# A change to a kernel

A Trainium2 kernel in raw Bass. Each change is traced through the code before it is run; then its result is given, and at the end why.

## The inputs

From the reference program:

~~~python
D_MODEL = 1024
BATCH = 1
SEQ = 256
DEPTH = 1
A_HEADS = 8
A_HEAD_DIM = 64
A_WIDTH = A_HEADS * A_HEAD_DIM
MOBA_BLOCK = 256
MOBA_TOPK = 3
MOBA_Q_CHUNK = 32
REL_BUCKETS = 32
REL_MAX_DIST = 128
B_HEADS = 8
B_HEAD_DIM = 64
B_WIDTH = B_HEADS * B_HEAD_DIM
DECAY_LORA = 64
AAA_LORA = 64
GATE_LORA = 160
GN_EPS = 64e-5
COL_A = 3 * A_WIDTH
COL_B = 3 * B_WIDTH + DECAY_LORA + AAA_LORA + GATE_LORA
COL_G = 2 * D_MODEL
TOTAL_IN = COL_A + COL_B + COL_G
PEER_HEADS = 8
PEER_NKEYS = 128
PEER_EXPERTS = PEER_NKEYS * PEER_NKEYS
PEER_TOPK = 16
PEER_QDIM = 256
PEER_HALF = PEER_QDIM // 2
PEER_CHUNK = 128
RMS_EPS = 1e-6
NEG = -1e30
kernel_name = 'moba_rwkv7_peer_hybrid'
_drawn_inputs = setup_inputs
def setup_inputs(seed: int = 0) -> dict:
    key = jax.random.key(seed)
    ks = jax.random.split(key, 26)
    f32 = jnp.float32
    L = DEPTH
    def nrm(k, shape, scale):
        return jax.random.normal(k, shape, f32) * scale
    ratio = jnp.arange(B_WIDTH, dtype=f32) / (B_WIDTH - 1)
    return {
        'x': nrm(ks[0], (BATCH, SEQ, D_MODEL), 1.0),
        'norm1_g': 1.0 + nrm(ks[1], (L, D_MODEL), 0.02),
        'w_in': nrm(ks[2], (L, D_MODEL, TOTAL_IN), D_MODEL ** -0.5),
        'rwkv_mu': jax.random.uniform(ks[3], (L, COL_B), f32),
        'w0': (-6.5 + 5.0 * ratio ** 0.85)[None, :] + nrm(ks[4], (L, B_WIDTH), 0.1),
        'w_lora_up': nrm(ks[5], (L, DECAY_LORA, B_WIDTH), 0.1),
        'a0': nrm(ks[6], (L, B_WIDTH), 0.1),
        'a_lora_up': nrm(ks[7], (L, AAA_LORA, B_WIDTH), AAA_LORA ** -0.5),
        'g_lora_up': nrm(ks[8], (L, GATE_LORA, B_WIDTH), GATE_LORA ** -0.5),
        'k_k': 0.85 + nrm(ks[9], (L, B_WIDTH), 0.05),
        'k_a': 1.0 + nrm(ks[10], (L, B_WIDTH), 0.05),
        'r_k': nrm(ks[11], (L, B_HEADS, B_HEAD_DIM), 0.1),
        'lnx_g': 1.0 + nrm(ks[12], (L, B_WIDTH), 0.02),
        'lnx_b': nrm(ks[13], (L, B_WIDTH), 0.02),
        'w_proj_a': nrm(ks[14], (L, A_WIDTH, D_MODEL), A_WIDTH ** -0.5),
        'w_proj_b': nrm(ks[15], (L, B_WIDTH, D_MODEL), B_WIDTH ** -0.5),
        'w_out': nrm(ks[16], (L, D_MODEL, D_MODEL), D_MODEL ** -0.5),
        'norm2_g': 1.0 + nrm(ks[17], (L, D_MODEL), 0.02),
        'peer_wq': nrm(ks[18], (L, D_MODEL, PEER_HEADS * PEER_QDIM), D_MODEL ** -0.5),
        'peer_subkeys': nrm(ks[19], (L, PEER_HEADS, 2, PEER_NKEYS, PEER_HALF), PEER_HALF ** -0.5),
        'peer_u': nrm(ks[20], (L, PEER_EXPERTS, D_MODEL), D_MODEL ** -0.5),
        'peer_v': nrm(ks[21], (L, PEER_EXPERTS, D_MODEL), 0.5),
        'rel_bias': nrm(ks[22], (A_HEADS, REL_BUCKETS), 0.5),
        'normf_g': 1.0 + nrm(ks[23], (D_MODEL,), 0.02),
    }
def setup_inputs(seed=0):
    import zlib
    import numpy as np
    out = dict(_drawn_inputs(seed))
    spreads = {}
    factors = {'lnx_g': 2.976, 'lnx_b': 2.873, 'normf_g': 2.902}
    for name, (base, spread) in spreads.items():
        noise = np.random.default_rng([zlib.crc32(name.encode()), seed]).standard_normal(out[name].shape)
        drawn = base * np.exp(spread * noise) if base else spread * noise
        out[name] = jnp.asarray(drawn.astype(out[name].dtype))
    for name, factor in factors.items():
        out[name] = (out[name] * factor).astype(out[name].dtype)
    return out
~~~

## The kernel

This version passes the check below. Parts that the changes do not touch are left out, as marked.

~~~python
import math
from contextlib import ExitStack
import concourse.bass as bass
from concourse import mybir
F32 = mybir.dt.float32
F32R = mybir.dt.float32r
BF16 = mybir.dt.bfloat16
U32 = mybir.dt.uint32
ALU = mybir.AluOpType
ACT = mybir.ActivationFunctionType
AX_X = mybir.AxisListType.X
P = 128
T = 256
NT = T // P
D = 1024
KT = D // P
HEADS = 8
HD = 64
W = HEADS * HD
CT = W // P
LORA = 64
GLORA = 160
NB_R = 16
NB_IN = 28
NB_GATE = 16
NKEYS = 128
TOPK = 16
RMS_EPS = 1e-6
GN_EPS = 64e-5
NEG = -1e30
LOWEST = -3.0e38
RAW = 4
HALF = NKEYS // 2
PICKS_AT = 12
V_N1, V_N2 = 0, 8
V_W0, V_A0, V_KK, V_KA, V_RK, V_LG, V_LB = 16, 20, 24, 28, 32, 36, 40
V_MU = 44
NMIX = 15
NVEC = V_MU + NMIX
C_ID, C_ONE, C_BLK, C_IOTA, C_M4, C_NM1, C_NM1T, C_LV = 0, 128, 256, 384, 512, 1024, 1152, 1280
LEVELS = [2, 4, 8, 16, 32, 64]
NCONST = C_LV + 128 * len(LEVELS)
def block_program(nc, x, w_in, w_proj, w_out, w_q, u_t, v_t, vecs, gain_row, lora_wa, lora_g, rel_bias_t, bucket_onehot,
                  consts, subkeys_t, out):
    with ExitStack() as ctx:
        def sb(name, shape, dt=F32):
            return ctx.enter_context(nc.sbuf_tensor(name, shape, dt))
        def sem(name):
            return ctx.enter_context(nc.semaphore(name))
        arena_at = -(-nc.sbuf_base // 32) * 32
        arena = sb("arena", [P, P * T])
        xT = sb("xT", [P, KT, T])
        xh = sb("xh", [P, KT, T], F32R)
        xl = sb("xl", [P, KT, T], F32R)
# ... lines 55 to 59 left out
        vec = sb("vec", [P, NVEC])
# ... lines 61 to 65 left out
        gt = sb("gt", [P, T])
        small = sb("small", [P, 96])
        rms = small[:, 56:60]
        kk_scale, gn_scale = small[:, 64:80], small[:, 80:96]
        PS = ctx.enter_context(nc.psum_tensor("PS", [P, 8, 512], F32))
        bias_dram = nc.dram_tensor("bias_rows", [HEADS, 512], F32, kind="Internal").ap()
        ident = con[:, C_ID:C_ID + P]
        ones = con[:, C_ONE:C_ONE + P]
# ... lines 74 to 80 left out
        def area(a, n, *shape):
            v = arena[:, a:a + n]
            if len(shape) == 2:
                return v.rearrange("p (a b) -> p a b", b=shape[1])
            if len(shape) == 3:
                return v.rearrange("p (a b c) -> p a b c", b=shape[1], c=shape[2])
            return v
        gates = area(0, 4096, 16, T)
        oh = nc.alloc_sbuf_tensor_at("oh", [P, KT, T], F32R, offset=arena_at + 4 * 4096)
        ol = nc.alloc_sbuf_tensor_at("ol", [P, KT, T], F32R, offset=arena_at + 4 * 6144)
# ... lines 91 to 93 left out
        sq = area(R0 + 10240, 2048, KT, T)
        xn = area(R0 + 15360, 2048, KT, T)
        q0, k0, v0 = NB_R, NB_R + CT, NB_R + 2 * CT
# ... lines 97 to 107 left out
        def slot(n):
            return area(R0 + 1024 * n, 1024, CT, T)
        gB, bonus, bh, kh, vtok = slot(0), slot(1), slot(4), slot(5), area(R0 + 6144, 1024, NT, W)
        KR = area(R0 + 2048, 2048, CT, 2, T)
# ... lines 112 to 115 left out
        E = area(R0 + 12288, CT * 2 * 129, CT, 2, 129)
# ... lines 117 to 120 left out
        X = area(R0 + 16384, 2048, 16, P)
        XT = area(R0 + 18432, 2048, 16, P)
# ... lines 123 to 125 left out
        ST = area(R0 + 24064, 256, CT, HD)
# ... lines 127 to 129 left out
        qT = area(16384, 4096, 16, T)
        subk = area(20480, 2048, 16, P)
        S = area(22528, 4096, 2, 16, P)
# ... lines 133 to 144 left out
        def query_reversed(a):
            return a.rearrange("p (n t) -> p n t", t=P)[:, :, ::-1]
        def bcast4(a):
            return con[:, a:a + P].unsqueeze(1).to_broadcast([P, 4, P])
        landed = [sem(f"unit_landed{j}") for j in range(RAW)]
        hi_made = sem("hi_made")
        lo_dve = sem("lo_made_by_vector")
        lo_pool = sem("lo_made_by_gpsimd")
        unit_done = sem("unit_multiplied")
        act_evac = sem("act_evacuated")
        dve_evac = sem("dve_evacuated")
# ... lines 156 to 161 left out
        sq_made, ss_made, rms_ps, scaled = sem("sq_made"), sem("ss_made"), sem("rms_spread"), sem("scaled")
        xh_made, xl_dve, xl_pool = sem("xh_made"), sem("xl_made_by_vector"), sem("xl_made_by_gpsimd")
        inv_made, root_made = sem("inverse_made"), sem("root_made")
# ... lines 165 to 180 left out
        p1_ps, p1_sb, x_ps, x_sb = sem("p1_ps"), sem("p1_sb"), sem("x_ps"), sem("x_sb")
        g_ps, g_sb, sk_ps, sk_sb, st_ps, st_sb = (sem("g_ps"), sem("g_sb"), sem("sk_ps"), sem("sk_sb"), sem("st_ps"),
                                                  sem("st_sb"))
        o_ps, o_sb, mu_ps, cen_sb, var_ps, ob_made = (sem("o_ps"), sem("o_sb"), sem("mu_ps"), sem("cen_sb"),
                                                      sem("var_ps"), sem("ob_made"))
        y_made, h_made = sem("y_made"), sem("h_made")
        subk_in, score_ps, score_sb = sem("subk_in"), sem("score_ps"), sem("score_sb")
        shift_made, exp_made, picks_made, picks_ps, picks_sb = (sem("shift_made"), sem("exp_made"), sem("picks_made"),
                                                                sem("picks_ps"), sem("picks_sb"))
        hot_made = sem("hot_made")
        hot_ps = sem("gates_made")
        gates_used = sem("gates_used")
        coef_made = sem("coef_made")
# ... lines 194 to 197 left out
        U_PROJ = NB_IN + NB_GATE
        U_OUT = U_PROJ + KT
        U_Q = U_OUT + KT
        U_U = U_Q + 2 * HEADS
        U_V = U_U + NKEYS
        block = ctx.enter_context(nc.Block())
        @block.sync
        def _(sp):
            def load(src, j):
                sp.dma_start(raw[:, j, :], src).then_inc(landed[j], 16)
            sp.dma_start(con[:, 0:C_M4], consts[:, 0:C_M4]).then_inc(const_in, 16)
            for n in range(NT):
                sp.dma_start(xin[:, n, :], x[P * n:P * n + P, :]).then_inc(x_in, 16)
            sp.dma_start(vec[:], vecs).then_inc(const_in, 16)
            for j in range(RAW):
                load(w_in[j], j)
# ... lines 214 to 246 left out
            with sp.Fori(1, 4) as i:
                for j in range(RAW):
                    sp.wait_ge(unit_done, 4 * i + (U_Q + j - 3))
                    load(w_q[4 * i + j], j)
            for j in range(RAW):
                sp.wait_ge(unit_done, U_U + j - 3)
                load(u_t[j], j)
            with sp.Fori(1, 32) as i:
                for j in range(RAW):
                    sp.wait_ge(unit_done, 4 * i + (U_U + j - 3))
                    load(u_t[4 * i + j], j)
            for j in range(RAW):
                sp.wait_ge(unit_done, U_V + j - 3)
                load(v_t[j], j)
            sp.wait_ge(coef_made, HALF + 2)
            sp.dma_start(gain_all, gain_row.to_broadcast([P, D])).then_inc(gain_in, 16)
            with sp.Fori(1, 32) as i:
                for j in range(RAW):
                    sp.wait_ge(unit_done, 4 * i + (U_V + j - 3))
                    load(v_t[4 * i + j], j)
            for n in range(4):
                sp.wait_ge(fin_sb, n + 1)
                sp.dma_start(out.rearrange("(n p) d -> n p d", p=P)[n // 2, :, 512 * (n % 2):512 * (n % 2) + 512],
                             result[:, n // 2, 512 * (n % 2):512 * (n % 2) + 512]).then_inc(stored, 16)
            sp.wait_ge(stored, 64)
        @block.tensor
        def _(pe):
            mm = nc.tensor.matmul
            LO_DVE_SKIP = U_OUT + 4 - NB_R
            def splits_ready(g, lo_sem, lo_count):
                pe.wait_ge(hi_made, g + 1)
                pe.wait_ge(lo_sem, lo_count)
            def product(ps, s, mh, ml, k0=0, k1=KT, tile_ready=None):
                for k in range(k0, k1):
                    if tile_ready:
                        tile_ready(k)
                    c = slice(P * k, P * k + P)
                    mm(ps, hi[:, s, c], mh[:, k, :], start=(k == k0), stop=False)
                    mm(ps, hi[:, s, c], ml[:, k, :], start=False, stop=False)
                    last = mm(ps, lo[:, s, c], mh[:, k, :], start=False, stop=(k == k1 - 1))
                return last
            def spread_rms(n):
                pe.wait_ge(root_made, n + 1)
                for t in range(NT):
                    last = mm(PS[:, 2, P * t:P * t + P], rms[:, t:t + 1].to_broadcast([P, P]), ident, start=True,
                              stop=True)
                last.then_inc(rms_ps, 1)
            def low_part_made(n):
                def wait(k):
                    if k < XL_POOL:
                        pe.wait_ge(xl_pool, XL_POOL * n + k + 1)
                    else:
                        pe.wait_ge(xl_dve, (KT - XL_POOL) * n + k - XL_POOL + 1)
                return wait
            pe.sem_inc(act_evac, 2)
            pe.sem_inc(hot_ps, 2)
            pe.wait_ge(x_in, 32)
            pe.wait_ge(const_in, 32)
            for b in range(4):
                for c in range(4):
                    k, n = 2 * b + c // 2, c % 2
                    last = nc.tensor.transpose(PS[:, 4 + b, P * c:P * c + P], xin[:, n, P * k:P * k + P], ident)
                last.then_inc(xt_ps, 1)
            spread_rms(0)
            def first_unit(i, j, tile_ready=None):
                splits_ready(4 * i + j, lo_dve, 4 * i + (j + 1))
                pe.wait_ge(act_evac, 4 * i + (j + 1))
                product(PS[:, j % 2, 0:T], j, xh, xl, tile_ready=tile_ready).then_inc(unit_done, 1)
            first_unit(0, 0, low_part_made(0))
            pe.wait_ge(lora_in, 80)
# ... lines 317 to 323 left out
            def in_unit(i, j):
                splits_ready(4 * i + j, lo_pool, 4 * i + (j + 1 - NB_R))
                pe.wait_ge(act_evac, 4 * i + (j + 1))
                product(PS[:, j % 2, 0:T], j, xh, xl).then_inc(unit_done, 1)
            def units(*gs):
                for g in gs:
                    in_unit(g // 4, g % 4)
# ... lines 331 to 344 left out
            def head_sums(bank, src):
                for n in range(NT):
                    for c in range(CT):
                        a = 8 * n + 2 * c
                        last = mm(PS[:, bank, a:a + 2], src[:, c, P * n:P * n + P], head_cols, start=True, stop=True)
                return last
            def spread_heads(bank, scale):
                for c in range(CT):
                    for n in range(NT):
                        a = 8 * n + 2 * c
                        b = T * (c % 2) + P * n
                        last = mm(PS[:, bank + c // 2, b:b + P], scale[:, HD * a:HD * a + P], ident, start=True,
                                  stop=True)
                return last
# ... lines 359 to 504 left out
            pe.wait_ge(gn_wide, 1)
            spread_heads(5, osb_flat).then_inc(gn_ps, 1)
            units(43)
            evacs = U_PROJ
            pe.wait_ge(act_evac, 2 + evacs)
            for g in range(U_PROJ, U_OUT):
                splits_ready(g, lo_pool, g + 1 - NB_R)
                if g >= U_PROJ + 2:
                    pe.wait_ge(dve_evac, g - U_PROJ - 1)
                product(PS[:, g % 2, 0:T], g % 4, oh, ol, 0, 4)
                pe.wait_ge(ob_made, 1)
                product(PS[:, g % 2, T:2 * T], g % 4, oh, ol, 4, 8).then_inc(unit_done, 1)
            def sum_squares(k):
                pe.wait_ge(sq_made, k + 1)
                for t in range(NT):
                    last = mm(PS[:, 2 + t, 0:1], sq[:, k, P * t:P * t + P], ones[:, 0:1], start=(k == 0),
                              stop=(k == KT - 1))
                return last
            for g in range(U_OUT, U_Q):
                splits_ready(g, *((lo_pool, g + 1 - NB_R) if g < U_OUT + 4 else (lo_dve, g + 1 - LO_DVE_SKIP)))
                if g >= U_OUT + 2:
                    pe.wait_ge(h_made, g - U_OUT - 1)
                else:
                    pe.wait_ge(dve_evac, g - U_PROJ - 1)
                product(PS[:, g % 2, 0:T], g % 4, xh, xl,
                        tile_ready=(lambda k: pe.wait_ge(y_made, k + 1)) if g == U_OUT else None
                        ).then_inc(unit_done, 1)
                if g >= U_OUT + 2:
                    sum_squares(g - U_OUT - 2)
            sum_squares(KT - 2)
            sum_squares(KT - 1).then_inc(ss_made, 1)
            spread_rms(1)
            def query_unit(i, j, tile_ready=None):
                splits_ready(4 * i + (U_Q + j), lo_dve, 4 * i + (U_Q + j + 1 - LO_DVE_SKIP))
                pe.wait_ge(act_evac, 4 * i + (U_PROJ + j + 1))
                product(PS[:, j % 2, 0:T], j, xh, xl, tile_ready=tile_ready).then_inc(unit_done, 1)
            for j in range(4):
                query_unit(0, j, None if j else low_part_made(1))
            with pe.Fori(1, 4) as i:
                for j in range(4):
                    query_unit(i, j)
            evacs += U_U - U_Q
            pe.wait_ge(act_evac, evacs + 2)
            pe.wait_ge(subk_in, 16)
            for m in range(8):
                n, q = m // 4, m % 4
                if m >= 4:
                    pe.wait_ge(score_sb, m - 3)
                for u in range(4 * q, 4 * q + 4):
                    last = mm(PS[:, 4 + m % 4, P * (u % 4):P * (u % 4) + P], qT[:, u, P * n:P * n + P], subk[:, u, :],
                              start=True, stop=True)
                last.then_inc(score_ps, 1)
            def expert_unit(i, j):
                splits_ready(4 * i + (U_U + j), lo_pool, 4 * i + (U_OUT + 4 - NB_R + j + 1))
                product(PS[:, U_BANKS[j], 0:T], j, xh, xl).then_inc(unit_done, 1)
            def gated_unit(i, j):
                n = 4 * i + (j - HALF)
                expert_unit(i, j)
                pe.wait_ge(hot_made, n + 1)
                pe.wait_ge(gates_used, n + 1)
                for k in range(4):
                    last = mm(PS[:, 2 + j % 2, P * k:P * k + P], oh1[:, j % 2, k, :], oh2[:, j % 2, k, :],
                              start=True, stop=True)
                last.then_inc(hot_ps, 1)
            pe.wait_ge(score_sb, 8)
            for j in range(4):
                expert_unit(0, j)
            with pe.Fori(1, PICKS_AT + 1) as i:
                for j in range(4):
                    pe.wait_ge(act_evac, 4 * i + (evacs + 2 + j - 3))
                    expert_unit(i, j)
            pe.wait_ge(picks_made, 1)
# ... lines 577 to 580 left out
            with pe.Fori(PICKS_AT + 1, HALF // 4) as i:
                for j in range(4):
                    pe.wait_ge(act_evac, 4 * i + (evacs + 2 + j - 3))
                    expert_unit(i, j)
            pe.wait_ge(picks_sb, 3)
            for j in range(4):
                pe.wait_ge(act_evac, evacs + 2 + HALF + j - 3)
                gated_unit(HALF // 4, j)
            with pe.Fori(HALF // 4 + 1, NKEYS // 4) as i:
# ... lines 590 to 592 left out
            evacs += NKEYS
            pe.wait_ge(act_evac, evacs + 2)
            pe.wait_ge(gates_used, HALF + 2)
            pe.wait_ge(zero_made, 1)
# ... lines 597 to 602 left out
            with pe.Fori(0, NKEYS // 4) as i:
                for j in range(4):
# ... lines 605 to 607 left out
                    for b in range(4):
# ... lines 609 to 613 left out
                        last = mm(o, gh[:, j, t], lo[:, j, c], start=False, stop=False, skip_group_check=True)
                    last.then_inc(unit_done, 1)
            for b in range(4):
                mm(PS[:, b, :], zeros[:, 0:P], zeros, start=False, stop=True,
                   skip_group_check=True).then_inc(acc_done, 1)
        @block.scalar
        def _(act):
            def make_hi(G, j):
                act.wait_ge(landed[j], 16 * G + 16)
                nc.scalar.copy(hi[:, j, :], raw[:, j, :]).then_inc(hi_made, 1)
            def next_hi(G, j):
                make_hi(G if j < 2 else G + 1, (j + 2) % 4)
            def rms_root(n):
                act.wait_ge(inv_made, n + 1)
                nc.scalar.activation(rms[:, 0:2], rms[:, 0:2], ACT.Sqrt).then_inc(root_made, 1)
            def operand_high(n):
                for k in range(KT):
                    act.wait_ge(scaled, KT * n + k + 1)
                    nc.scalar.copy(xh[:, k, :], xn[:, k, :]).then_inc(xh_made, 1)
            nc.scalar.preload_act_table(ACT.Sqrt)
            act.wait_ge(x_in, 32)
            for n in range(NT):
                nc.scalar.activation(sq.rearrange("p a b -> p (a b)")[:, D * n:D * n + D], xin[:, n, :], ACT.Square,
                                     accum_out=rms[:, n:n + 1]).then_inc(ss_made, 1)
            make_hi(0, 0)
            rms_root(0)
            operand_high(0)
            make_hi(0, 1)
            def in_evac(i, j):
                next_hi(i, j)
                act.wait_ge(unit_done, 4 * i + (j + 1))
                nc.scalar.copy(pT[:, 4 * i + j, :], PS[:, j % 2, 0:T]).then_inc(act_evac, 1)
            def gate_evac(*gs):
                for g in gs:
                    next_hi(g // 4, g % 4)
                    act.wait_ge(unit_done, g + 1)
                    nc.scalar.activation(gates[:, (g - NB_IN - 4) % NB_GATE, :], PS[:, g % 2, 0:T],
                                         ACT.Sigmoid).then_inc(act_evac, 1)
            in_evac(0, 0)
            act.wait_ge(rows_ps, 1)
            nc.scalar.copy(rowsb[0:HEADS, :], PS[0:HEADS, 3, :]).then_inc(rows_sb, 1)
            for j in range(1, 4):
                in_evac(0, j)
# ... lines 657 to 693 left out
            for n in range(NT):
                act.wait_ge(vA_ps, n + 1)
                nc.scalar.copy(vtokA[:, n, :], PS[:, 4 + n, :]).then_inc(vA_sb, 1)
            gate_evac(28, 29, 30, 31)
            for n, dst in enumerate((vtok[:, 0, :], vtok[:, 1, :], tokk, tokb)):
                act.wait_ge(tok_ps, n + 1)
                nc.scalar.copy(dst, PS[:, (6, 7, 2, 3)[n], :]).then_inc(tok_sb, 1)
            act.wait_ge(sc_max, 2)
            for h in range(HEADS):
# ... lines 703 to 705 left out
            for h in range(HEADS):
                act.wait_ge(pt_ps, h + 1)
                nc.scalar.copy(PT01[:, h, :], PS[:, h % 4, 0:T]).then_inc(pt_sb, 1)
                nc.scalar.copy(PT2[:, h, :], PS[:, h % 4, T:T + P]).then_inc(pt_sb, 1)
            gate_evac(32, 33, 34)
            for n in range(4 * len(LEVELS) - 4):
                act.wait_ge(flip_ps, n + 1)
                q = n % 4
                nc.scalar.copy(XT[:, 4 * q:4 * q + 4, :].rearrange("p a b -> p (a b)"), PS[:, q, :]).then_inc(flip_sb, 1)
            gate_evac(*range(35, 42))
            act.wait_ge(gn_inv, 1)
            nc.scalar.activation(gn_scale, gn_scale, ACT.Sqrt).then_inc(gn_root, 1)
            gate_evac(42, 43)
            for g in range(U_PROJ, U_Q):
                next_hi(g // 4, g % 4)
            nc.scalar.preload_act_table(ACT.Sqrt)
            rms_root(1)
            operand_high(1)
            with act.Fori(0, 4) as i:
                for j in range(4):
                    next_hi(i + U_Q // 4, j)
                    act.wait_ge(unit_done, 4 * i + (U_Q + j + 1))
                    nc.scalar.copy(qT[:, 4 * i + j, :], PS[:, j % 2, 0:T]).then_inc(act_evac, 1)
            for m in range(8):
                act.wait_ge(score_ps, m + 1)
                nc.scalar.copy(S[:, m // 4, 4 * (m % 4):4 * (m % 4) + 4, :].rearrange("p a b -> p (a b)"),
                               PS[:, 4 + m % 4, :]).then_inc(score_sb, 1)
            nc.scalar.preload_act_table(ACT.Gelu)
            with act.Fori(0, PICKS_AT) as i:
                for j in range(4):
                    next_hi(i + U_U // 4, j)
                    act.wait_ge(unit_done, 4 * i + (U_U + j + 1))
                    nc.scalar.activation(coef[:, 4 * i + j, :], PS[:, U_BANKS[j], 0:T], ACT.Gelu).then_inc(act_evac, 1)
            act.wait_ge(shift_made, 2)
            nc.scalar.activation(bvs, bvs, ACT.Exp).then_inc(exp_made, 1)
            nc.scalar.preload_act_table(ACT.Gelu)
            with act.Fori(PICKS_AT, HALF // 4) as i:
                for j in range(4):
                    next_hi(i + U_U // 4, j)
                    act.wait_ge(unit_done, 4 * i + (U_U + j + 1))
                    nc.scalar.activation(coef[:, 4 * i + j, :], PS[:, U_BANKS[j], 0:T], ACT.Gelu).then_inc(act_evac, 1)
            with act.Fori(HALF // 4, NKEYS // 4) as i:
                for j in range(4):
                    next_hi(i + U_U // 4, j)
                    act.wait_ge(unit_done, 4 * i + (U_U + j + 1))
                    h = PS[:, U_BANKS[j], 0:T]
                    nc.scalar.activation(h, h, ACT.Gelu).then_inc(act_evac, 1)
            def make_gh(i, j):
                act.wait_ge(unit_done, 4 * i + (U_V + j - 3))
                nc.scalar.copy(gh[:, j % 4, :], coef[:, 4 * i + j, :]).then_inc(gh_made, 1)
            act.wait_ge(coef_made, HALF + 2)
            make_gh(0, 0)
# ... lines 758 to 776 left out
        def _(pool):
            def make_lo(i, j):
                pool.wait_ge(hi_made, 4 * i + (j + 1))
                nc.gpsimd.tensor_tensor(lo[:, j, :], raw[:, j, :], hi[:, j, :].bitcast(F32),
                                        ALU.subtract).then_inc(lo_pool, 1)
            def operand_low(n):
                for k in range(XL_POOL):
                    pool.wait_ge(xh_made, KT * n + k + 1)
                    nc.gpsimd.tensor_tensor(xl[:, k, :], xn[:, k, :], xh[:, k, :].bitcast(F32),
                                            ALU.subtract).then_inc(xl_pool, 1)
            operand_low(0)
            with pool.Fori(NB_R // 4, NB_IN // 4 + 1) as i:
                for j in range(4):
                    make_lo(i, j)
            pool.wait_ge(mask_in, 16)
            for q in range(2):
                pool.wait_ge(mat_sb, 4 * q + 4)
                nc.gpsimd.tensor_tensor(XT[:, 4 * q:4 * q + 4, :], mats[:, 4 * q:4 * q + 4, 2, :], bcast4(C_NM1T),
                                        ALU.mult).then_inc(xt_masked, 1)
                pool.wait_ge(xt_masked, q + 1)
                nc.gpsimd.tensor_tensor(XT[:, 4 * q:4 * q + 4, :], XT[:, 4 * q:4 * q + 4, :], bcast4(C_ID),
                                        ALU.add).then_inc(xt_made, 1)
            with pool.Fori(NB_IN // 4 + 1, U_OUT // 4 + 1) as i:
                for j in range(4):
                    make_lo(i, j)
            operand_low(1)
            with pool.Fori(0, NKEYS // 4) as i:
                for j in range(4):
                    make_lo(i + U_U // 4, j)
        @block.vector
        def _(dve):
            steps = [0]
            def link(ins):
                steps[0] += 1
                ins.then_inc(dve_step, 1)
                dve.wait_ge(dve_step, steps[0])
            V = nc.vector
            def make_lo(g, j):
                dve.wait_ge(hi_made, g)
                V.tensor_tensor(lo[:, j, :], raw[:, j, :], hi[:, j, :].bitcast(F32),
                                ALU.subtract).then_inc(lo_dve, 1)
            def per_channel(a):
                return vec[:, a:a + 1]
            def rms_inverse(dst, src, inv):
                link(V.tensor_scalar(dst, src, 1.0 / D, RMS_EPS, ALU.mult, ALU.add))
                V.reciprocal(dst, dst).then_inc(inv, 1)
            def rms_scale(n, gain):
                dve.wait_ge(rms_ps, n + 1)
                for k in range(KT):
                    V.scalar_tensor_tensor(out=xn[:, k, :], in0=xT[:, k, :], scalar=per_channel(gain + k),
                                           in1=PS[:, 2, 0:T], op0=ALU.mult, op1=ALU.mult).then_inc(scaled, 1)
                for k in range(XL_POOL, KT):
                    dve.wait_ge(xh_made, KT * n + k + 1)
                    V.tensor_tensor(xl[:, k, :], xn[:, k, :], xh[:, k, :].bitcast(F32), ALU.subtract).then_inc(xl_dve, 1)
            V.memset(relb[0:64, :], NEG).then_inc(dve_step, 1)
            steps[0] += 1
            for b in range(4):
                dve.wait_ge(xt_ps, b + 1)
                V.tensor_copy(xT[:, 2 * b:2 * b + 2, :], PS[:, 4 + b, :].rearrange("p (a b) -> p a b", a=2)
                              ).then_inc(xt_sb, 1)
            dve.wait_ge(ss_made, NT)
            rms_inverse(rms[:, 0:2], rms[:, 0:2], inv_made)
            make_lo(1, 0)
            dve.wait_ge(xt_sb, 4)
            rms_scale(0, V_N1)
            for j in range(1, 4):
                make_lo(j + 1, j)
            with dve.Fori(1, NB_R // 4) as i:
                for j in range(4):
                    make_lo(4 * i + (j + 1), j)
            dve.wait_ge(act_evac, 2 + NB_R)
            m15 = pT[:, 0:NMIX, :]
            V.tensor_tensor(mix[:, :, 1:T], m15[:, :, 0:T - 1], m15[:, :, 1:T], ALU.subtract)
# ... lines 850 to 854 left out
            def split_out(dst0, src):
                link(V.tensor_copy(oh[:, dst0[0]:dst0[1], :], src))
                return V.tensor_tensor(ol[:, dst0[0]:dst0[1], :], src, oh[:, dst0[0]:dst0[1], :].bitcast(F32),
                                       ALU.subtract)
# ... lines 859 to 927 left out
            def bank4(b):
                return PS[:, b, :].rearrange("p (a b) -> p a b", a=4)
# ... lines 930 to 992 left out
            V.tensor_copy(osb_flat.rearrange("p (a b) -> p a b", b=HD),
                          gn_scale.unsqueeze(2).to_broadcast([P, 16, HD])).then_inc(gn_wide, 1)
            dve.wait_ge(gn_ps, 1)
            for b in range(2):
                last = V.tensor_tensor(ocen[:, 2 * b:2 * b + 2, :], ocen[:, 2 * b:2 * b + 2, :],
                                       PS[:, 5 + b, :].rearrange("p (a b) -> p a b", a=2), ALU.mult)
            link(last)
            link(V.tensor_tensor(ocen, ocen, bonus, ALU.add))
            split_out((4, 8), ocen).then_inc(ob_made, 1)
            ya, yb = xn[:, 0, :], xn[:, 1, :]
            dve.wait_ge(act_evac, 2 + U_PROJ)
            for g in range(U_PROJ, U_OUT):
                k = g - U_PROJ
                dve.wait_ge(unit_done, g + 1)
                V.tensor_tensor(ya, PS[:, g % 2, 0:T], gates[:, k, :], ALU.mult)
                last = V.tensor_tensor(yb, PS[:, g % 2, T:2 * T], gates[:, KT + k, :], ALU.mult)
                last.then_inc(dve_evac, 1)
                dve.wait_ge(dve_evac, k + 1)
                link(V.tensor_tensor(ya, ya, yb, ALU.add))
                link(V.tensor_copy(xh[:, k, :], ya))
                V.tensor_tensor(xl[:, k, :], ya, xh[:, k, :].bitcast(F32), ALU.subtract).then_inc(y_made, 1)
                dve.wait_ge(y_made, k + 1)
            for g in range(U_OUT, U_Q):
                if g >= U_OUT + 2:
                    make_lo(g + 3, (g + 2) % 4)
                k = g - U_OUT
                dve.wait_ge(unit_done, g + 1)
                V.tensor_tensor(xT[:, k, :], xT[:, k, :], PS[:, g % 2, 0:T], ALU.add).then_inc(h_made, 1)
                dve.wait_ge(h_made, k + 1)
                V.tensor_tensor(sq[:, k, :], xT[:, k, :], xT[:, k, :], ALU.mult).then_inc(sq_made, 1)
            dve.wait_ge(ss_made, NT + 1)
            rms_inverse(rms[:, 0:2].unsqueeze(2), PS[:, 2:4, 0:1], inv_made)
            rms_scale(1, V_N2)
            for j in (2, 3):
                make_lo(U_Q + j + 1, j)
            with dve.Fori(1, 4) as i:
                for j in range(4):
                    make_lo(4 * i + (U_Q + j + 1), j)
            for n in range(NT):
                dve.wait_ge(score_sb, 8)
                def top16(values, vals, idx):
                    N = len(values)
                    for u in range(N):
                        last = V.max(vals[u][:, 0:8], values[u])
                    link(last)
                    for u in range(N):
                        last = V.max_index(idx[u][:, 0:8], vals[u][:, 0:8], values[u])
                    link(last)
                    for u in range(N):
                        last = V.match_replace(values[u], vals[u][:, 0:8], values[u], LOWEST)
                    link(last)
                    for u in range(N):
                        last = V.max(vals[u][:, 8:16], values[u])
                    link(last)
                    for u in range(N):
                        last = V.max_index(idx[u][:, 8:16], vals[u][:, 8:16], values[u])
                    link(last)
# ... lines 1050 to 1091 left out
            def one_hots(i, j):
                dve.wait_ge(hot_ps, 4 * i + (j + 1))
                for k in range(4):
                    t = 16 * i + (4 * j + k)
                    V.tensor_scalar(oh1[:, j % 2, k, :], iota_ps, i1T[:, bass.ds(t, 1)], gT[:, bass.ds(t, 1)],
                                    ALU.is_equal, ALU.mult)
                V.tensor_tensor(oh2[:, j % 2], iota_ps.unsqueeze(1).to_broadcast([P, 4, P]),
                                i2T[:, bass.ds(16 * i + 4 * j, 4)].unsqueeze(2).to_broadcast([P, 4, P]),
                                ALU.is_equal).then_inc(hot_made, 1)
            def coefficients(i, j):
                n = 4 * i + j
                dve.wait_ge(hot_ps, n + 3)
                dve.wait_ge(coef_made, n + 2)
                c = coef[:, :, bass.ds(4 * n, 4)]
                V.tensor_tensor(c, PS[:, 2 + j % 2, :].rearrange("p (t k) -> p k t", t=4), c,
                                ALU.mult).then_inc(gates_used, 1)
                dve.wait_ge(act_evac, n + (2 + U_PROJ + 16 + HALF + 1))
                dve.wait_ge(gates_used, n + 3)
                c = coef[:, n + HALF, :]
                V.tensor_tensor(c, PS[:, U_BANKS[j], 0:T], c, ALU.mult).then_inc(coef_made, 1)
# ... lines 1112 to 1125 left out
            with dve.Fori(0, NKEYS // 4) as i:
                for j in range(4):
                    dve.wait_ge(gh_made, 4 * i + (j + 1))
                    V.tensor_tensor(gl[:, j, :], coef[:, 4 * i + j, :], gh[:, j, :].bitcast(F32),
                                    ALU.subtract).then_inc(gl_made, 1)
                    make_lo(4 * i + (U_V + j + 1), j)
            dve.wait_ge(gain_in, 16)
# ... lines 1133 to 1140 left out
                h = slice(512 * (b % 2), 512 * (b % 2) + 512)
                V.scalar_tensor_tensor(out=result[:, b // 2, h], in0=PS[:, b, :], scalar=rms[:, b // 2 * 2:b // 2 * 2 + 1],
                                       in1=gain_all[:, h], op0=ALU.mult, op1=ALU.mult).then_inc(fin_sb, 1)
XL_POOL = 5
S_BANKS = [6, 7, 2, 3]
U_BANKS = [0, 1, 4, 5]
REL_ROW = 1
BIAS_OUT, BIAS_IN = 5, 8
def chunk_head(m):
    return m // 8, HD * (m % 8 // 4), m % 4
def shape_constants(np):
    r = np.arange(P)
    c = np.zeros((P, NCONST), np.float32)
# ... lines 1154 to 1160 left out
    def lower_left(n):
        t, s = r[:, None], r[None, :]
        return (t // (2 * n) == s // (2 * n)) & (t // n % 2 == 1) & (s // n % 2 == 0)
# ... lines 1164 to 1179 left out
def kernel(**inputs):
# ... lines 1181 to 1185 left out
    def units(w):
        n = w.shape[1] // P
        return _np.ascontiguousarray(w.reshape(KT, P, n, P).transpose(2, 1, 0, 3)).reshape(n, P, D)
    def cols(a):
        return a.reshape(-1, P).T
# ... lines 1191 to 1222 left out
    for name, a in arrays.items():
        a = _np.ascontiguousarray(a)
        sent[f"in_{name}"] = a
        args.append(nc.dram_tensor(f"in_{name}", a.shape, _mybir.dt.from_np(a.dtype), kind="ExternalInput").ap())
    args.append(nc.dram_tensor("out_0", (T, D), F32, kind="ExternalOutput").ap())
# ... lines 1228 to 1231 left out
~~~

## The check

Each version is built for the chip and then run in the instruction-level simulator with its race detector on. The run must end, and the outputs must be finite and agree with the reference within bounds. A version can fail by a data race, a semaphore race, a deadlock, NaN or inf, wrong values, a read of memory that it has not written, or a refusal by the build. The simulator fills memory that was never written with NaN and refuses most reads of bytes that still belong to an earlier tile. The race detector takes semaphore waits and drains, with what follows from them, as order. Queue order serves between TensorE's matmuls and transposes, except in the row-tile case below; on another engine it does not order a compute instruction's write after an earlier compute instruction's read, whatever the distance. It also counts as data races, when nothing orders them, two engines on one PSUM bank and 32-partition quadrant, reads included; two matmuls from different row tiles of one tiling mode into one bank and quadrant; and two Pool instructions in which different Q7 cores both read or both write the same 16 partitions, the cores being counted from each operand's start partition. A wait on an engine's compute instruction covers its earlier compute instructions. Most reads of SBUF or PSUM bytes last written under another tensor's name are refused, padding included.

## Change 1, to the kernel above

~~~diff
--- before.py
+++ after.py
@@ -184,6 +184,9 @@
         o_ps, o_sb, mu_ps, cen_sb, var_ps, ob_made = (sem("o_ps"), sem("o_sb"), sem("mu_ps"), sem("cen_sb"),
                                                       sem("var_ps"), sem("ob_made"))
         y_made, h_made = sem("y_made"), sem("h_made")
+        ysum_made, yh_made = sem("gated_sum_made"), sem("y_high_made")
+        qh_made, ql_made, h_kept, sums_made = (sem("query_high_made"), sem("query_low_made"), sem("h_kept"),
+                                               sem("square_sums_made"))
         subk_in, score_ps, score_sb = sem("subk_in"), sem("score_ps"), sem("score_sb")
         shift_made, exp_made, picks_made, picks_ps, picks_sb = (sem("shift_made"), sem("exp_made"), sem("picks_made"),
                                                                 sem("picks_ps"), sem("picks_sb"))
@@ -272,7 +275,7 @@
         @block.tensor
         def _(pe):
             mm = nc.tensor.matmul
-            LO_DVE_SKIP = U_OUT + 4 - NB_R
+            LO_DVE_SKIP = U_Q - NB_R
             def splits_ready(g, lo_sem, lo_count):
                 pe.wait_ge(hi_made, g + 1)
                 pe.wait_ge(lo_sem, lo_count)
@@ -285,10 +288,10 @@
                     mm(ps, hi[:, s, c], ml[:, k, :], start=False, stop=False)
                     last = mm(ps, lo[:, s, c], mh[:, k, :], start=False, stop=(k == k1 - 1))
                 return last
-            def spread_rms(n):
+            def spread_rms(n, bank):
                 pe.wait_ge(root_made, n + 1)
                 for t in range(NT):
-                    last = mm(PS[:, 2, P * t:P * t + P], rms[:, t:t + 1].to_broadcast([P, P]), ident, start=True,
+                    last = mm(PS[:, bank, P * t:P * t + P], rms[:, t:t + 1].to_broadcast([P, P]), ident, start=True,
                               stop=True)
                 last.then_inc(rms_ps, 1)
             def low_part_made(n):
@@ -307,7 +310,7 @@
                     k, n = 2 * b + c // 2, c % 2
                     last = nc.tensor.transpose(PS[:, 4 + b, P * c:P * c + P], xin[:, n, P * k:P * k + P], ident)
                 last.then_inc(xt_ps, 1)
-            spread_rms(0)
+            spread_rms(0, 2)
             def first_unit(i, j, tile_ready=None):
                 splits_ready(4 * i + j, lo_dve, 4 * i + (j + 1))
                 pe.wait_ge(act_evac, 4 * i + (j + 1))
@@ -508,39 +511,40 @@
             evacs = U_PROJ
             pe.wait_ge(act_evac, 2 + evacs)
             for g in range(U_PROJ, U_OUT):
+                k = g - U_PROJ
                 splits_ready(g, lo_pool, g + 1 - NB_R)
-                if g >= U_PROJ + 2:
-                    pe.wait_ge(dve_evac, g - U_PROJ - 1)
-                product(PS[:, g % 2, 0:T], g % 4, oh, ol, 0, 4)
-                pe.wait_ge(ob_made, 1)
-                product(PS[:, g % 2, T:2 * T], g % 4, oh, ol, 4, 8).then_inc(unit_done, 1)
-            def sum_squares(k):
-                pe.wait_ge(sq_made, k + 1)
-                for t in range(NT):
-                    last = mm(PS[:, 2 + t, 0:1], sq[:, k, P * t:P * t + P], ones[:, 0:1], start=(k == 0),
-                              stop=(k == KT - 1))
-                return last
+                if k >= 3:
+                    pe.wait_ge(y_made, k - 2)
+                product(PS[:, PROJ_BANKS[k % 3], 0:T], g % 4, oh, ol, 0, 4)
+                if k == 0:
+                    pe.wait_ge(ob_made, 1)
+                product(PS[:, PROJ_BANKS[k % 3], T:2 * T], g % 4, oh, ol, 4, 8).then_inc(unit_done, 1)
             for g in range(U_OUT, U_Q):
-                splits_ready(g, *((lo_pool, g + 1 - NB_R) if g < U_OUT + 4 else (lo_dve, g + 1 - LO_DVE_SKIP)))
-                if g >= U_OUT + 2:
-                    pe.wait_ge(h_made, g - U_OUT - 1)
-                else:
-                    pe.wait_ge(dve_evac, g - U_PROJ - 1)
-                product(PS[:, g % 2, 0:T], g % 4, xh, xl,
-                        tile_ready=(lambda k: pe.wait_ge(y_made, k + 1)) if g == U_OUT else None
-                        ).then_inc(unit_done, 1)
-                if g >= U_OUT + 2:
-                    sum_squares(g - U_OUT - 2)
-            sum_squares(KT - 2)
-            sum_squares(KT - 1).then_inc(ss_made, 1)
-            spread_rms(1)
+                k = g - U_OUT
+                splits_ready(g, lo_pool, g + 1 - NB_R)
+                if k >= 4:
+                    pe.wait_ge(ql_made, k - 3)
+                    pe.wait_ge(sq_made, k - 3)
+                    pe.wait_ge(h_kept, k - 3)
+                product(PS[:, OUT_BANKS[k % 4], 0:T], g % 4, xh, xl,
+                        tile_ready=(lambda k: pe.wait_ge(y_made, k + 1)) if k == 0 else None).then_inc(unit_done, 1)
             def query_unit(i, j, tile_ready=None):
                 splits_ready(4 * i + (U_Q + j), lo_dve, 4 * i + (U_Q + j + 1 - LO_DVE_SKIP))
                 pe.wait_ge(act_evac, 4 * i + (U_PROJ + j + 1))
-                product(PS[:, j % 2, 0:T], j, xh, xl, tile_ready=tile_ready).then_inc(unit_done, 1)
-            for j in range(4):
-                query_unit(0, j, None if j else low_part_made(1))
-            with pe.Fori(1, 4) as i:
+                product(PS[:, j % 2, 0:T], j, oh, ol, tile_ready=tile_ready).then_inc(unit_done, 1)
+            query_unit(0, 0, lambda k: pe.wait_ge(ql_made, k + 1))
+            query_unit(0, 1)
+            query_unit(0, 2)
+            pe.wait_ge(sums_made, 1)
+            for t in range(NT):
+                last = mm(PS[:, 7, t:t + 1], gt[:, P * t:P * t + P], ones[:, 0:1], start=True, stop=True)
+            last.then_inc(ss_made, 1)
+            query_unit(0, 3)
+            query_unit(1, 0)
+            spread_rms(1, 6)
+            for j in range(1, 4):
+                query_unit(1, j)
+            with pe.Fori(2, 4) as i:
                 for j in range(4):
                     query_unit(i, j)
             evacs += U_U - U_Q
@@ -554,9 +558,9 @@
                     last = mm(PS[:, 4 + m % 4, P * (u % 4):P * (u % 4) + P], qT[:, u, P * n:P * n + P], subk[:, u, :],
                               start=True, stop=True)
                 last.then_inc(score_ps, 1)
-            def expert_unit(i, j):
-                splits_ready(4 * i + (U_U + j), lo_pool, 4 * i + (U_OUT + 4 - NB_R + j + 1))
-                product(PS[:, U_BANKS[j], 0:T], j, xh, xl).then_inc(unit_done, 1)
+            def expert_unit(i, j, tile_ready=None):
+                splits_ready(4 * i + (U_U + j), lo_pool, 4 * i + (U_Q - NB_R + j + 1))
+                product(PS[:, U_BANKS[j], 0:T], j, xh, xl, tile_ready=tile_ready).then_inc(unit_done, 1)
             def gated_unit(i, j):
                 n = 4 * i + (j - HALF)
                 expert_unit(i, j)
@@ -567,7 +571,8 @@
                               start=True, stop=True)
                 last.then_inc(hot_ps, 1)
             pe.wait_ge(score_sb, 8)
-            for j in range(4):
+            expert_unit(0, 0, low_part_made(1))
+            for j in range(1, 4):
                 expert_unit(0, j)
             with pe.Fori(1, PICKS_AT + 1) as i:
                 for j in range(4):
@@ -626,8 +631,8 @@
             def rms_root(n):
                 act.wait_ge(inv_made, n + 1)
                 nc.scalar.activation(rms[:, 0:2], rms[:, 0:2], ACT.Sqrt).then_inc(root_made, 1)
-            def operand_high(n):
-                for k in range(KT):
+            def operand_high(n, k0=0, k1=KT):
+                for k in range(k0, k1):
                     act.wait_ge(scaled, KT * n + k + 1)
                     nc.scalar.copy(xh[:, k, :], xn[:, k, :]).then_inc(xh_made, 1)
             nc.scalar.preload_act_table(ACT.Sqrt)
@@ -716,20 +721,38 @@
             act.wait_ge(gn_inv, 1)
             nc.scalar.activation(gn_scale, gn_scale, ACT.Sqrt).then_inc(gn_root, 1)
             gate_evac(42, 43)
-            for g in range(U_PROJ, U_Q):
+            for g in range(U_PROJ, U_OUT):
+                k = g - U_PROJ
                 next_hi(g // 4, g % 4)
+                act.wait_ge(ysum_made, k + 1)
+                nc.scalar.copy(xh[:, k, :], PS[:, PROJ_BANKS[k % 3], 0:T]).then_inc(yh_made, 1)
+            for g in range(U_OUT, U_Q):
+                k = g - U_OUT
+                next_hi(g // 4, g % 4)
+                h = PS[:, OUT_BANKS[k % 4], 0:T]
+                act.wait_ge(h_made, k + 1)
+                nc.scalar.activation(oh[:, k, :], h, ACT.Copy, scale=vec[:, V_N2 + k:V_N2 + k + 1]).then_inc(qh_made, 1)
+                nc.scalar.copy(xT[:, k, :], h).then_inc(h_kept, 1)
+            def query_evac(i, j):
+                next_hi(i + U_Q // 4, j)
+                act.wait_ge(unit_done, 4 * i + (U_Q + j + 1))
+                nc.scalar.copy(qT[:, 4 * i + j, :], PS[:, j % 2, 0:T]).then_inc(act_evac, 1)
             nc.scalar.preload_act_table(ACT.Sqrt)
+            for j in range(4):
+                query_evac(0, j)
             rms_root(1)
-            operand_high(1)
-            with act.Fori(0, 4) as i:
-                for j in range(4):
-                    next_hi(i + U_Q // 4, j)
-                    act.wait_ge(unit_done, 4 * i + (U_Q + j + 1))
-                    nc.scalar.copy(qT[:, 4 * i + j, :], PS[:, j % 2, 0:T]).then_inc(act_evac, 1)
+            for j in range(4):
+                query_evac(1, j)
+                if j:
+                    operand_high(1, 2 * j - 2, 2 * j)
+            operand_high(1, 6, 8)
+            with act.Fori(2, 4) as i:
+                for j in range(4):
+                    query_evac(i, j)
             for m in range(8):
                 act.wait_ge(score_ps, m + 1)
-                nc.scalar.copy(S[:, m // 4, 4 * (m % 4):4 * (m % 4) + 4, :].rearrange("p a b -> p (a b)"),
-                               PS[:, 4 + m % 4, :]).then_inc(score_sb, 1)
+                nc.scalar.activation(S[:, m // 4, 4 * (m % 4):4 * (m % 4) + 4, :].rearrange("p a b -> p (a b)"),
+                                     PS[:, 4 + m % 4, :], ACT.Copy, scale=rms[:, m // 4:m // 4 + 1]).then_inc(score_sb, 1)
             nc.scalar.preload_act_table(ACT.Gelu)
             with act.Fori(0, PICKS_AT) as i:
                 for j in range(4):
@@ -796,7 +819,7 @@
                 pool.wait_ge(xt_masked, q + 1)
                 nc.gpsimd.tensor_tensor(XT[:, 4 * q:4 * q + 4, :], XT[:, 4 * q:4 * q + 4, :], bcast4(C_ID),
                                         ALU.add).then_inc(xt_made, 1)
-            with pool.Fori(NB_IN // 4 + 1, U_OUT // 4 + 1) as i:
+            with pool.Fori(NB_IN // 4 + 1, U_Q // 4) as i:
                 for j in range(4):
                     make_lo(i, j)
             operand_low(1)
@@ -820,11 +843,12 @@
             def rms_inverse(dst, src, inv):
                 link(V.tensor_scalar(dst, src, 1.0 / D, RMS_EPS, ALU.mult, ALU.add))
                 V.reciprocal(dst, dst).then_inc(inv, 1)
-            def rms_scale(n, gain):
+            def rms_scale(n, gain, bank, k0=0, k1=KT):
                 dve.wait_ge(rms_ps, n + 1)
-                for k in range(KT):
+                for k in range(k0, k1):
                     V.scalar_tensor_tensor(out=xn[:, k, :], in0=xT[:, k, :], scalar=per_channel(gain + k),
-                                           in1=PS[:, 2, 0:T], op0=ALU.mult, op1=ALU.mult).then_inc(scaled, 1)
+                                           in1=PS[:, bank, 0:T], op0=ALU.mult, op1=ALU.mult).then_inc(scaled, 1)
+            def operand_low(n):
                 for k in range(XL_POOL, KT):
                     dve.wait_ge(xh_made, KT * n + k + 1)
                     V.tensor_tensor(xl[:, k, :], xn[:, k, :], xh[:, k, :].bitcast(F32), ALU.subtract).then_inc(xl_dve, 1)
@@ -838,7 +862,8 @@
             rms_inverse(rms[:, 0:2], rms[:, 0:2], inv_made)
             make_lo(1, 0)
             dve.wait_ge(xt_sb, 4)
-            rms_scale(0, V_N1)
+            rms_scale(0, V_N1, 2)
+            operand_low(0)
             for j in range(1, 4):
                 make_lo(j + 1, j)
             with dve.Fori(1, NB_R // 4) as i:
@@ -999,35 +1024,56 @@
             link(last)
             link(V.tensor_tensor(ocen, ocen, bonus, ALU.add))
             split_out((4, 8), ocen).then_inc(ob_made, 1)
-            ya, yb = xn[:, 0, :], xn[:, 1, :]
+            def y_low(k):
+                dve.wait_ge(yh_made, k + 1)
+                V.tensor_tensor(xl[:, k, :], PS[:, PROJ_BANKS[k % 3], 0:T], xh[:, k, :].bitcast(F32),
+                                ALU.subtract).then_inc(y_made, 1)
             dve.wait_ge(act_evac, 2 + U_PROJ)
-            for g in range(U_PROJ, U_OUT):
-                k = g - U_PROJ
-                dve.wait_ge(unit_done, g + 1)
-                V.tensor_tensor(ya, PS[:, g % 2, 0:T], gates[:, k, :], ALU.mult)
-                last = V.tensor_tensor(yb, PS[:, g % 2, T:2 * T], gates[:, KT + k, :], ALU.mult)
-                last.then_inc(dve_evac, 1)
-                dve.wait_ge(dve_evac, k + 1)
-                link(V.tensor_tensor(ya, ya, yb, ALU.add))
-                link(V.tensor_copy(xh[:, k, :], ya))
-                V.tensor_tensor(xl[:, k, :], ya, xh[:, k, :].bitcast(F32), ALU.subtract).then_inc(y_made, 1)
-                dve.wait_ge(y_made, k + 1)
-            for g in range(U_OUT, U_Q):
-                if g >= U_OUT + 2:
-                    make_lo(g + 3, (g + 2) % 4)
-                k = g - U_OUT
-                dve.wait_ge(unit_done, g + 1)
-                V.tensor_tensor(xT[:, k, :], xT[:, k, :], PS[:, g % 2, 0:T], ALU.add).then_inc(h_made, 1)
-                dve.wait_ge(h_made, k + 1)
-                V.tensor_tensor(sq[:, k, :], xT[:, k, :], xT[:, k, :], ALU.mult).then_inc(sq_made, 1)
+            for k in range(KT):
+                pa, pb = PS[:, PROJ_BANKS[k % 3], 0:T], PS[:, PROJ_BANKS[k % 3], T:2 * T]
+                dve.wait_ge(unit_done, U_PROJ + k + 1)
+                yb = xn[:, k % 2, :]
+                V.tensor_tensor(pa, pa, gates[:, k, :], ALU.mult)
+                link(V.tensor_tensor(yb, pb, gates[:, KT + k, :], ALU.mult))
+                V.tensor_tensor(pa, pa, yb, ALU.add).then_inc(ysum_made, 1)
+                if k:
+                    y_low(k - 1)
+            y_low(KT - 1)
+            def query_low(k):
+                dve.wait_ge(qh_made, k + 1)
+                V.scalar_tensor_tensor(out=ol[:, k, :], in0=PS[:, OUT_BANKS[k % 4], 0:T], scalar=per_channel(V_N2 + k),
+                                       in1=oh[:, k, :].bitcast(F32), op0=ALU.mult, op1=ALU.subtract).then_inc(ql_made, 1)
+            def square(k):
+                h = PS[:, OUT_BANKS[k % 4], 0:T]
+                dve.wait_ge(h_kept, k + 1)
+                V.tensor_tensor(sq[:, k, :], h, xT[:, k, :], ALU.mult).then_inc(sq_made, 1)
+            for k in range(KT):
+                h = PS[:, OUT_BANKS[k % 4], 0:T]
+                dve.wait_ge(unit_done, U_OUT + k + 1)
+                V.tensor_tensor(h, xT[:, k, :], h, ALU.add).then_inc(h_made, 1)
+                if k:
+                    square(k - 1)
+                    query_low(k - 1)
+                if k == 6:
+                    make_lo(U_Q + 1, 0)
+            query_low(KT - 1)
+            square(KT - 1)
+            make_lo(U_Q + 2, 1)
+            dve.wait_ge(sq_made, KT)
+            V.tensor_reduce(gt[:], sq.rearrange("p k t -> p t k"), AX_X, ALU.add).then_inc(sums_made, 1)
+            make_lo(U_Q + 3, 2)
+            make_lo(U_Q + 4, 3)
             dve.wait_ge(ss_made, NT + 1)
-            rms_inverse(rms[:, 0:2].unsqueeze(2), PS[:, 2:4, 0:1], inv_made)
-            rms_scale(1, V_N2)
-            for j in (2, 3):
-                make_lo(U_Q + j + 1, j)
-            with dve.Fori(1, 4) as i:
+            rms_inverse(rms[:, 0:2], PS[:, 7, 0:2], inv_made)
+            for j in range(4):
+                make_lo(U_Q + 4 + j + 1, j)
+                if j:
+                    rms_scale(1, V_N2, 6, 2 * j - 2, 2 * j)
+            rms_scale(1, V_N2, 6, 6, 8)
+            with dve.Fori(2, 4) as i:
                 for j in range(4):
                     make_lo(4 * i + (U_Q + j + 1), j)
+            operand_low(1)
             for n in range(NT):
                 dve.wait_ge(score_sb, 8)
                 def top16(values, vals, idx):
@@ -1144,6 +1190,8 @@
 XL_POOL = 5
 S_BANKS = [6, 7, 2, 3]
 U_BANKS = [0, 1, 4, 5]
+PROJ_BANKS = [0, 1, 7]
+OUT_BANKS = [2, 3, 4, 5]
 REL_ROW = 1
 BIAS_OUT, BIAS_IN = 5, 8
 def chunk_head(m):
~~~

### Trace

1. Hunks in order.
 - Seven semaphores added: `ysum_made`, `yh_made`, `qh_made`, `ql_made`, `h_kept`, `sums_made`, and the reused `ss_made` moves to a new producer position.
 - PE: `LO_DVE_SKIP = U_Q - NB_R`; `spread_rms` takes a bank (2, later 6).
 - PE: projection units go to banks 0, 1, 7; output units to banks 2 to 5; query units multiply `oh`/`ol`; square sums go to bank 7; the xl wait moves to `expert_unit(0, 0, low_part_made(1))`.
 - ACT: makes `xh` from PSUM, makes `oh`, copies h to `xT`, interleaves `operand_high(1)` with query evacuations, scales the scores by `rms`.
 - Pool: the lo loop runs to `U_Q // 4`.
 - DVE: in-place PSUM sums, `y_low`, `query_low`, `square`, a reduce into `gt`, and `operand_low(1)` after the query lo parts.
 - Constants `PROJ_BANKS`, `OUT_BANKS`.

2. Lo counts. The constants give U_PROJ=44, U_OUT=52, U_Q=60, U_U=76, U_V=204. Pool makes units 16 to 31, then i=8..14 makes 32 to 59, so `lo_pool` reaches 44. Unit 59 waits for 59+1-16=44. DVE made units 0 to 15 (16), so unit 60 waits for 61-44=17, its first new one. `expert_unit(0,0)` waits for 60-16+1=45. All agree. The waits for the U_V units are among the left-out lines and are not judged.

3. Projection banks. Unit k=3 returns to bank 0 after `pe.wait_ge(y_made, k - 2)`, that is 1, which is `y_low(0)`. k=7 returns to bank 1 after y_made 5, which is `y_low(4)`. `y_low(k)` itself waits for `yh_made`, so the ACT read has ended too. Bank 7 at k=2 comes after the `ob_made` wait at k=0, which covers earlier DVE work.

4. Can ACT and DVE meet in one bank here? ACT reads bank k%3 after ysum_made k+1. DVE meanwhile runs `y_low(k-1)` and then unit k+1, in the other two banks. It returns to bank k%3 only after yh_made k+1. No meeting.
 `yb = xn[:, k % 2, :]` is rewritten at k=2 after its read at k=0. `y_low(0)` in iteration 1 waited for yh_made 1, which followed ysum_made 1, so that write is ordered. The `link` before the sum covers both preceding products.

5. Operands. Each VectorE instruction takes at most one PSUM tensor as input, for example `pa` with `gates`, `pa` with `yb`, `h` with `xT`, PSUM with `oh`. That keeps the limit of at most one PSUM input that the Trainium skill states in "PSUM — Partial Sum Buffer". PSUM writes are F32. The sums matmul writes columns 0 and 1 of bank 7, each a complete group with start and stop, so nothing accumulates across them.

6. Deadlock at the output units? DVE at k=6 calls `make_lo(U_Q + 1, 0)`, waiting for hi_made 61. ACT makes hi 60 at g=58, before its h_made 7 wait. Its raw load needs unit_done 57, and unit 56 needs only ql, sq and h_kept at 1. DVE provides those at k=1. Hi 62 and 63 come from `query_evac(0,0)` and `(0,1)`, after PE unit 60, which needs ql_made 8 and lo_dve 17; both precede on DVE. It moves on.

7. Output bank order, middle trip k=3 (bank 5). DVE adds in place and raises h_made 4. ACT then issues two reads of that bank: the `activation(oh[:, k, :], h, ...)` with `qh_made`, and `nc.scalar.copy(xT[:, k, :], h).then_inc(h_kept, 1)`. In iteration 4, DVE adds in bank 2, then runs `square(3)` first. `square` waits for `h_kept` 4, so both ACT reads have ended. `query_low(3)` follows on the same bank. The DVE wait for h_kept keeps the engines apart for every k up to 6. PE reuse of bank 2 at k=4 waits for ql, sq and h_kept at 1.

8. Last trip k=7, bank OUT_BANKS[3]=5. After the loop the order is the other way:
 `query_low(KT - 1)`
 `square(KT - 1)`
 Is the h_kept 8 wait passed before `query_low(7)` reads? `query_low` has only `dve.wait_ge(qh_made, k + 1)`, here 8. The last h_kept wait before it is `square(6)`, with 7. ACT raises qh_made 8 at the end of its first read of bank 5 and then reads bank 5 again for `xT[:, 7, :]`. DVE therefore reads `PS[:, 5, 0:T]` unordered with that ACT copy. Neither waits for the other until `square(7)`, which stands after. Both span all four quadrants. The check counts reads too, and the Trainium skill ("PSUM — Partial Sum Buffer") reports that a ScalarE read with a VectorE read on one bank and quadrant raises the collision.

9. Could another wait order them? Between `square(6)`'s h_kept 7 and the read stand only `query_low(6)`'s qh_made 7 wait, `make_lo(61, 0)` at k==6 (before iteration 7) and qh_made 8. None depends on the copy at k=7. On ACT, the copy directly follows the `oh` activation with no wait for DVE. The pair is open, and in time both become ready at the same event.

10. Query and sum phase. PE writes bank 7 only after sums_made, and y_made 8 was already waited for. `gt` is filled by the reduce after `dve.wait_ge(sq_made, KT)`. Bank 6 is read by `rms_scale` before the DVE lo parts of units 68 and on, which PE waits for ahead of the scores. ACT's scale operand `rms` is settled through root_made, rms_ps and scaled.

11. Moved xl wait. `operand_low(1)` on DVE reads `xn[:, 5:8]` after the lo part of unit 75; nothing PE waits for before the scores covers it. Pool's reads of `xn[:, 0:5]` are likewise waited for only in `expert_unit(0,0)`, after `score_sb` 8. The definition of R0 is left out. `ol` ends at float 8192, and ST ending at R0+24320 must fit in 32768, so R0 is probably 8192. Then `xn` covers 23552 to 25600, inside S (22528 to 26624), which ACT writes at the scores. Before the change unit 60 waited for those xl parts. `subk_in` cannot supply the order for DVE, since SP issues the later `w_q` loads after it. A second unordered pair is likely here, resting on an unseen base.

12. Weighing. The bank 5 double read of step 8 rests on printed lines alone, is present on every schedule and is met first. The overlap of `xn` and S would be the same kind of failure later. No count or deadlock fault was found before either. The forecast is a data race, in the form of a PSUM bank conflict between the ScalarE copy to `xT[:, 7, :]` and the VectorE `query_low(7)`.

Verdict before the run: it fails with a data race (chance of passing: 3 in 100).

### Result

The version failed with a data race.

~~~text
PsumBankConflict: PSUM bank conflict (core 0): DVE READ(PS) and the earlier Activation READ(PS) both use PSUM bank 5, partitions 0-31, and nothing orders them: the earlier instruction is Activation instruction #234 and engine DVE is only synchronized with Activation instructions through #233.
Prior Instruction I-4185 : ACT TensorCopy out=[dt.float32@xT_set+1792:[[2048, 128], [1, 256]]] in=[dt.float32@PS_set+2560:[[4096, 128], [1, 256]]]  update:S[h_kept]++1
Current Instruction I-5221 : DVE TensorScalarPtr wait:S[query_high_made]>=8 out=[dt.float32r@ol_51_set+1792:[[2048, 128], [1, 256]]] in=[dt.float32@PS_set+2560:[[4096, 128], [1, 256]], dt.float32@vec_set+15:[[59, 128], [1, 1]], dt.float32@oh_50_set+1792:[[2048, 128], [1, 256]]] op0=AluOpType.mult reverse0=False op1=AluOpType.subtract reverse1=False apply_transpose=False is_tensor_scalar_addr=False is_scalar_tensor_tensor=True is_tensor_tensor_scan=False negate_second_output=False  update:S[query_low_made]++1
~~~

## Trying a fix

Step 8 found this fault: ACT's `h_kept` copy I-4185 and DVE's `query_low(7)`, I-5221, both read bank 5. `square(KT - 1)` must precede `query_low(KT - 1)`. Step 11's likely `xn`/`S` race needs PE's xl waits before the scores, whose `score_ps` orders ACT.

~~~diff
--- before.py
+++ after.py
@@ -551,4 +551,6 @@
             pe.wait_ge(act_evac, evacs + 2)
             pe.wait_ge(subk_in, 16)
+            for k in range(KT):
+                low_part_made(1)(k)
             for m in range(8):
                 n, q = m // 4, m % 4
@@ -1057,6 +1059,6 @@
                 if k == 6:
                     make_lo(U_Q + 1, 0)
+            square(KT - 1)
             query_low(KT - 1)
-            square(KT - 1)
             make_lo(U_Q + 2, 1)
             dve.wait_ge(sq_made, KT)
~~~

`square(7)` now waits for `h_kept` 8 before either VectorE read of bank 5, so both ScalarE reads have ended. The new PE waits reach `xl_pool` 10 and `xl_dve` 6; their makers need only `xh_made` 16, raised before the scores, so no deadlock follows. ACT's score writes then come after every read of `xn`. The remaining risk lies in left-out lines, such as the counts of the `U_V` units or another overlap in the arena. Chance of passing: 77 in 100.

The patched version passed the check.

The run confirms the patched version on the simulator, not on a chip. The swap cures the bank 5 conflict. The xl hunk, not tested alone, rests on the left-out `R0`. It holds PE's scores back, though a wait on ACT before its writes to `S` would do.

"their makers need only `xh_made` 16" is false: Pool's needs 13 and follows lo parts that wait for `hi_made` up to 60, and VectorE's `operand_low(1)` follows lo parts that wait for `hi_made` up to 76. ScalarE raises that 76 in `query_evac(3, 1)`, which PE's `act_evac` wait ahead of the new waits already covers, so there is still no deadlock.

## Why change 1 failed

Two engines' accesses to one PSUM bank and quadrant that nothing orders conflict even when both read; the rule is the check's, and the Trainium skill ("PSUM — Partial Sum Buffer") measures it on trn2. Before the change VectorE alone read the output banks, so no second reader existed.

A chip is exposed too: overlapping ScalarE and VectorE reads raise `PSUM_COLLISION` and mostly return wrong data. No chip run of this kernel is shown.

The trace in hindsight. The forecast was right, and step 8 decided it.

Step 1: "Seven semaphores added" is false; six are new, and `ss_made` already existed.

Step 6: "DVE provides those at k=1" holds for `ql_made` and `sq_made` only; `h_kept` is raised by ScalarE's copy, whose nearest wait is for `h_made` 1, so no deadlock follows. Nor does unit 56 need "only" those three: `splits_ready` also makes it wait for `hi_made` 57 and `lo_pool` 41. ScalarE makes that high part at g=54, before its `h_made` 3 wait, so the conclusion holds. Also, unit 62's high part is not "after PE unit 60": `next_hi` in `query_evac(0, 0)` stands before the `unit_done` 61 wait. Unit 63's does come after it.

Step 9: `make_lo(U_Q + 1, 0)` is not between `square(6)`'s h_kept 7 wait and the read; it ends iteration 6, and `square(6)` runs in iteration 7.

Step 11 guessed R0 and the place of the `subk_in` load, both left out. The patched version orders the reads of `xn` before the writes to S, so that overlap cannot race in it. The failing run stopped earlier, so in the failing version the second race stays likely.

To carry over. When two engines share a PSUM bank inside a software-pipelined loop, trace the epilogue separately: if it swaps two calls, the wait inside the second no longer covers the first, and unless another wait orders them, even two reads conflict.
